# A change to a kernel

A Trainium2 kernel in raw Bass. Each change is traced through the code before it is run; then its result is given, and at the end why.

## The inputs

From the reference program:

~~~python
D_MODEL = 2048
BATCH = 1
SEQ = 256
DEPTH = 2
GRID_W = 64
CTX_LEN = 256
N_MIXERS = 2
N_POOL_LAYERS = (DEPTH + 1) // 2
N_MLA_LAYERS = DEPTH // 2
POOL_WINDOWS = (2, 4, 8, 16)
POOL_GROUPS = len(POOL_WINDOWS)
POOL_GW = D_MODEL // POOL_GROUPS
N_HEADS = 16
Q_LORA = 512
KV_LORA = 512
QK_NOPE = 128
ROPE_DIM = 64
AXIS_DIM = ROPE_DIM // 2
V_DIM = 128
QK_DIM = QK_NOPE + ROPE_DIM
ATTN_SCALE = QK_DIM ** -0.5
ROPE_BASE = 10000.0
Q_BLOCK = 128
D_FF = ((8 * D_MODEL // 3 + 255) // 256) * 256
RMS_EPS = 1e-6
N_MOD = 6
kernel_name = "interleaved_pool_mla_prefix_dit"
_drawn_inputs = setup_inputs
def setup_inputs(seed: int = 0) -> dict:
    key = jax.random.key(seed)
    ks = jax.random.split(key, 18)
    D = D_MODEL
    def nrm(k, shape, scale):
        return jax.random.normal(k, shape, jnp.float32) * scale
    return {
        "x": nrm(ks[0], (BATCH, SEQ, D), 1.0),
        "c": nrm(ks[1], (BATCH, D), 1.0),
        "ctx": nrm(ks[2], (BATCH, CTX_LEN, D), 1.0),
        "c_ctx": nrm(ks[3], (D,), 1.0),
        "ada_w": nrm(ks[4], (DEPTH, D, N_MOD * D), 0.5 * D ** -0.5),
        "ada_b": nrm(ks[5], (DEPTH, N_MOD * D), 0.01),
        "norm_g": 1.0 + nrm(ks[6], (DEPTH, 4, D), 0.05),
        "pool_w": nrm(ks[7], (N_POOL_LAYERS, POOL_GROUPS, POOL_GW, POOL_GW), POOL_GW ** -0.5),
        "pool_scale": 1.0 + nrm(ks[8], (N_POOL_LAYERS, D), 0.1),
        "mla_w_dqkv": nrm(ks[9], (N_MLA_LAYERS, D, Q_LORA + KV_LORA + ROPE_DIM), D ** -0.5),
        "mla_q_norm": 1.0 + nrm(ks[10], (N_MLA_LAYERS, Q_LORA), 0.05),
        "mla_w_uq": nrm(ks[11], (N_MLA_LAYERS, Q_LORA, N_HEADS * QK_DIM), Q_LORA ** -0.5),
        "mla_kv_norm": 1.0 + nrm(ks[12], (N_MLA_LAYERS, KV_LORA), 0.05),
        "mla_w_ukv": nrm(ks[13], (N_MLA_LAYERS, KV_LORA, N_HEADS * (QK_NOPE + V_DIM)), KV_LORA ** -0.5),
        "mla_w_o": nrm(ks[14], (N_MLA_LAYERS, N_HEADS * V_DIM, D), (N_HEADS * V_DIM) ** -0.5),
        "ffn_w1": nrm(ks[15], (DEPTH, D, D_FF), D ** -0.5),
        "ffn_w3": nrm(ks[16], (DEPTH, D, D_FF), D ** -0.5),
        "ffn_w2": nrm(ks[17], (DEPTH, D_FF, D), D_FF ** -0.5),
    }
def setup_inputs(seed=0):
    import zlib
    import numpy as np
    out = dict(_drawn_inputs(seed))
    spreads = {}
    factors = {'mla_q_norm': 8.0, 'mla_kv_norm': 3.955}
    for name, (base, spread) in spreads.items():
        noise = np.random.default_rng([zlib.crc32(name.encode()), seed]).standard_normal(out[name].shape)
        drawn = base * np.exp(spread * noise) if base else spread * noise
        out[name] = __import__('jax').numpy.asarray(drawn.astype(out[name].dtype))
    for name, factor in factors.items():
        out[name] = (out[name] * factor).astype(out[name].dtype)
    return out
~~~

## The kernel

This version passes the check below. Parts that the changes do not touch are left out, as marked.

~~~python
from contextlib import ExitStack
import numpy as np
import concourse.bass as bass
from concourse import mybir
F32 = mybir.dt.float32
F32R = mybir.dt.float32r
ALU = mybir.AluOpType
ACT = mybir.ActivationFunctionType
AX = mybir.AxisListType
P = 128
D = 2048
KT = D // P
SEQ, CTX = 256, 256
TOK = CTX + SEQ
DFF = 5632
# ... lines 16 to 19 left out
LT = LORA // P
# ... lines 21 to 26 left out
RAW_SLOTS = 4
UNIT = 1024
CHUNK = 512
CHUNKS = N_MOD * D // CHUNK
ADA_U = KT * CHUNK // UNIT
FFN_IT = DFF // 256
W_U = KT * 256 // UNIT
W2_U = 2 * D // UNIT
N_TOK = 0
N_ADA0 = N_TOK + 8
N_POOL, M_POOL = N_ADA0 + CHUNKS * ADA_U, 0
N_FFN0, M_FFN0 = N_POOL + 8, M_POOL + 8
ADA_LOOPED = FFN_IT
N_ADA1 = N_FFN0 + FFN_IT * (2 * W_U + W2_U + ADA_U)
N_DQKV, M_DQKV = N_ADA1 + (CHUNKS - ADA_LOOPED) * ADA_U, M_FFN0 + FFN_IT * (2 * W_U + W2_U)
DQKV_U = 4 * 4 + 2
N_HEADS, M_HEADS = N_DQKV + DQKV_U, M_DQKV + DQKV_U
N_WO, M_WO = N_HEADS + 2 * HEADS, M_HEADS + 2 * HEADS
N_FFN1, M_FFN1 = N_WO + 32, M_WO + 32
def program(nc, x, ctx, c, c_ctx, ada_w, ada_b, norm_g, pool_w, pool_scale, w_dqkv, q_norm, w_uq,
            kv_norm, w_ukv, w_o, ffn_w1, ffn_w3, ffn_w2, mats, rope_tables, pool_inv, out):
    stack = ExitStack()
    def sem(name):
        return stack.enter_context(nc.semaphore(name))
# ... lines 51 to 54 left out
    Y_AT, H_AT, U_AT, HC_AT, RAW_AT, SPLIT_AT, MISC_AT = (k * KB for k in (0, 32, 64, 128, 144, 160, 192))
    Y = at("mixer_or_ffn_out", Y_AT, [KT, TOK])
    H = at("stream", H_AT, [KT, TOK])
    U = at("sublayer_in_hilo", U_AT, [2, KT, TOK], F32R)
    HC = at("ffn_hidden_hilo", HC_AT, [2, 2, 2, TOK], F32R)
    RAW = at("raw_units", RAW_AT, [RAW_SLOTS, UNIT])
# ... lines 61 to 68 left out
    COL = misc("scale_gate_cols", [8, 2, KT])
    VEC = misc("param_cols", [P + 2 * 96 + 56])
    SIL = misc("silu_cols", [KT, 32])
    RSTD = misc("rstd", [TOK])
    ACC = misc("square_sum", [TOK])
    SQ = misc("squares", [2, TOK])
    SMALL = misc("softmax_cols", [4, 4])
    ONES = misc("ones", [P])
    assert base + off[0] <= nc.sbuf_usable_end, (off[0], nc.sbuf_usable_end)
    IDENT, SEL, SWAP = MATS[:, 0:P], MATS[:, P:P + 2], MATS[:, P + 2:P + 2 + P]
# ... lines 79 to 82 left out
    TMP = at("norm_tmp", HC_AT, [2, TOK])
# ... lines 84 to 91 left out
    LSQ_KV = at("kv_latent_squares", Y_AT + 18 * KB, [LT, TOK])
# ... lines 93 to 96 left out
    KVL = at("kv_latent_hilo", U_AT, [2, LT, TOK], F32R)
    QL = at("q_latent_hilo", U_AT + 16 * KB, [2, LT, SEQ], F32R)
# ... lines 99 to 101 left out
    V = at("v_hilo", U_AT + 40 * KB, [2, 2, 2, TOK], F32R)
    PT = at("probs_T_hilo", U_AT + 56 * KB, [2, 4, SEQ], F32R)
    KR = at("k_rope_hilo", HC_AT, [2, TOK], F32R)
    PR = at("probs", HC_AT + 4 * KB, [2, 2, TOK])
    QF = at("q_rope_raw", HC_AT + 12 * KB, [SEQ])
    QS = at("q_rope_sin_part", HC_AT + 13 * KB, [SEQ])
    Y1 = at("attn_projected", U_AT + 48 * KB, [KT, SEQ])
    COS, SIN = H[:, 0, 0:SEQ], H[:, 1, 0:SEQ]
    OUTT = at("out_rows", U_AT, [2, D])
    PS = [stack.enter_context(nc.psum_tensor(f"bank{b}", [P, 512], F32)) for b in range(8)]
    raw_full = [sem(f"raw_full{s}") for s in range(RAW_SLOTS)]
    raw_done = [sem(f"raw_done{s}") for s in range(RAW_SLOTS)]
# ... lines 114 to 120 stand in the diff
    col_ready = sem("col_ready")
    out_stored = sem("out_stored")
    def stage_sems(name, *parts):
        return {s: sem(f"{name}_{s}") for s in parts}
    stats = stage_sems("stats", "sq", "acc", "ss", "var", "std", "rstd")
# ... lines 126 to 132 stand in the diff
    norm03, norm10 = norm_stage(3, "t", "h"), norm_stage(4, "t", "hi", "lo")
    norm11, norm12 = norm_stage(5, "t", "h"), norm_stage(6, "t", "hi", "lo")
    norm13 = norm_stage(7, "t", "h")
    pool = {k: sem(f"pool_{k}") for k in ("t", "u", "partial", "s", "m", "d", "hi", "lo", "y")}
    ffn = [{k: sem(f"ffn{l}_{k}") for k in ("silu", "hf", "hi", "lo", "y", "y_free")} for l in range(2)]
    dq = {k: sem(f"dqkv_{k}") for k in ("evac", "sq", "ss", "var", "std", "rstd", "t", "hi", "lo",
                                        "swap", "sin", "cos", "rot", "krhi", "krlo")}
    hd = {k: sem(f"head_{k}") for k in ("qpe", "qn_hi", "qn_lo", "qf", "swap", "sin", "cos", "rot", "qr_hi",
# ... lines 141 to 143 left out
    wo_y = sem("wo_y")
    out_T, out_a, out_b = sem("out_T"), sem("out_a"), sem("out_b")
# ... lines 146 to 148 left out
    def ffn_units(l):
        return 2 * W_U + W2_U + (ADA_U if l == 0 else 0)
    def unit_parts(n, m):
        raw = RAW[:, n % RAW_SLOTS, :]
        slot = m % RAW_SLOTS
        if M_DQKV + 16 <= m < M_DQKV + DQKV_U:
            return [(raw[:, 0:8 * ROPE].rearrange("p (k r) -> p k r", k=8).unsqueeze(2).to_broadcast([P, 8, 2, ROPE]),
                     lambda hl: SPL[:, slot, hl, :].rearrange("p (k h r) -> p k h r", k=8, h=2))]
        if M_HEADS <= m < M_WO and (m - M_HEADS) % 4 < 2:
            cols = raw[:, 0:4 * QK].rearrange("p (k h q) -> p k h q", k=2, h=2)
            def split(hl, lo, hi):
                return SPL[:, slot, hl, 0:4 * QK].rearrange("p (k q) -> p k q", k=2)[:, :, lo:hi].rearrange(
                    "p k (h q) -> p k h q", h=2)
# ... lines 162 to 172 stand in the diff
    def _(sp):
        sp.dma_start(MATS[:, :], mats).then_inc(consts_in, 16)
        def load(n, src, dst=None, rt=0):
            slot = n % RAW_SLOTS
            if n >= RAW_SLOTS:
                sp.wait_ge(raw_done[slot], n // RAW_SLOTS + rt)
            sp.dma_start(RAW[:, slot, :] if dst is None else dst, src).then_inc(raw_full[slot], 16)
# ... lines 180 to 188 stand in the diff
            if n == 1:
                sp.dma_start(ROWS[:, 0, :], norm_g.rearrange("a b (k p) -> (a b k) p", p=P)).then_inc(rows_in, 16)
                for l in range(2):
# ... lines 192 to 198 left out
        with sp.Fori(0, CHUNKS // 2) as i:
            for b in range(2):
                load_chunk(N_ADA0 + b * ADA_U, 0, 2 * i + b, i * (2 * ADA_U // RAW_SLOTS))
        for u in range(8):
            load(N_POOL + u, pool_w[0, u // 2].rearrange("(k p) n -> p k n", p=P)[:, 2 * (u % 2):2 * (u % 2) + 2, :],
                 tiled(N_POOL + u, 2, 512))
        def load_ffn(l, n_base):
# ... lines 206 to 219 stand in the diff
            step = ffn_units(l)
            n = up(n_base, 0)
            with sp.Fori(0, (FFN_IT - 2) // 2) as j:
                for b in range(2):
                    rt = j * (2 * step // RAW_SLOTS)
                    down(up(n + b * step, 2 * j + 1 + b, rt), 2 * j + b, rt)
            n += (FFN_IT - 2) * step
            down(up(n, FFN_IT - 1), FFN_IT - 2)
            down(n + step, FFN_IT - 1)
        load_ffn(0, N_FFN0)
# ... lines 230 to 237 left out
        sp.wait_ge(norm10["hi"], KT)
        sp.wait_ge(norm10["lo"], KT)
# ... lines 240 to 263 left out
    def _(pe):
        def mac3(ps, w_hi, w_lo, x_hi, x_lo, first, last):
            nc.tensor.matmul(ps, w_hi, x_hi, start=first, stop=False)
            nc.tensor.matmul(ps, w_hi, x_lo, start=False, stop=False)
            return nc.tensor.matmul(ps, w_lo, x_hi, start=False, stop=last)
        def split_wait(n, rt=0):
            pe.wait_ge(raw_done[n % RAW_SLOTS], n // RAW_SLOTS + 1 + rt)
        def unit(m):
# ... lines 272 to 291 stand in the diff
        nc.tensor.transpose(PS[4][:, 0:P], ROWS[:, 0, :], IDENT)
        nc.tensor.transpose(PS[4][:, P:P + 96], ROWS[0:96, 1, :], IDENT[0:96, 0:96])
        nc.tensor.transpose(PS[4][:, P + 96:P + 192], ROWS[0:96, 2, :], IDENT[0:96, 0:96])
        nc.tensor.transpose(PS[4][:, S_COL:S_COL + 56], ROWS[0:56, 3, :], IDENT[0:56, 0:56]).then_inc(vec_T, 1)
        for n in range(8):
            full_wait(pe, n)
# ... lines 298 to 300 left out
            for half in range(2):
                for t in range(4):
                    f = (4 * half + t) * P
                    mm = nc.tensor.transpose(PS[2 * (n % 2) + half][:, t * P:(t + 1) * P],
                                             RAW[:, n % RAW_SLOTS, f:f + P], IDENT)
                mm.then_inc(tok_T if half == 0 else raw_done[n % RAW_SLOTS], 1)
        pe.wait_ge(ones_ready, 1)
# ... lines 308 to 311 left out
        def chunk0(n, b, chunk, rt=0, waits=True):
            if waits:
                pe.wait_ge(ada_row, chunk - 1)
            ada_product(n, PS[b], rt)
        def select0(b, chunk, waits=True):
            pe.wait_ge(ada_row, chunk + 1)
            if waits:
                pe.wait_ge(mod_ready, 2 * (chunk - 1))
            ada_select(SQ[:, b, :], PS[2 + b])
        chunk0(N_ADA0, 0, 0, waits=False)
        chunk0(N_ADA0 + ADA_U, 1, 1, waits=False)
# ... lines 323 to 332 left out
        for u in range(8):
            g, m = u // 2, M_POOL + u
            split_wait(N_POOL + u)
            pe.wait_ge(pool["lo"], 2 * (u + 1))
            w_hi, w_lo = unit(m)
# ... lines 338 to 342 left out
            for k2 in range(2):
                kt = 2 * u + k2
                for t in range(4):
                    f = k2 * 512 + t * P
                    mm = mac3(PS[4 * (g % 2) + t][:, :], w_hi[:, f:f + P], w_lo[:, f:f + P],
                              U[:, 0, kt, :], U[:, 1, kt, :], kt % 4 == 0, kt % 4 == 3)
            mm.then_inc(mult_done, 1)
# ... lines 350 to 384 stand in the diff
                for u in range(W2_U):
                    split_wait(n + u, rt)
                    w_hi, w_lo = unit(m + u)
                    for b in range(4):
                        pe.wait_ge(s["y_free"], 16 * i + 4 * u + b + 1)
                        for f2 in range(2):
                            f = f2 * 512 + b * P
                            mm = mac3(PS[4 + b][:, 0:nt], w_hi[:, f:f + P], w_lo[:, f:f + P],
                                      HC[:, slot, 0, f2, 0:nt], HC[:, slot, 1, f2, 0:nt], f2 == 0, f2 == 1)
                        mm.then_inc(s["y"] if b < 3 else mult_done, 1)
            n, m = up(n_base, m_base, 0, first=True)
# ... lines 396 to 407 left out
        for k in range(CHUNKS - ADA_LOOPED):
            chunk = CHUNKS + ADA_LOOPED + k
            pe.wait_ge(ffn[0]["y_free"], 4 + 16 * FFN_IT)
            pe.wait_ge(mod_ready, 2 * chunk)
            ada_product(N_ADA1 + k * ADA_U, PS[4])
            pe.wait_ge(ada_row, chunk + 1)
# ... lines 414 to 416 left out
        for pr in range(4):
            c0, nt = (CTX, SEQ) if pr < 2 else (0, TOK)
            for u in range(4):
# ... lines 420 to 423 left out
                w_hi, w_lo = unit(m)
                for k4 in range(4):
                    kt = 4 * u + k4
                    for a in range(2):
                        f = k4 * 256 + a * P
                        mm = mac3(PS[2 * pr + a][:, 0:nt], w_hi[:, f:f + P], w_lo[:, f:f + P],
# ... lines 430 to 432 left out
        for u in range(2):
            split_wait(N_DQKV + 16 + u)
            w_hi, w_lo = unit(M_DQKV + 16 + u)
            for k8 in range(8):
                kt = 8 * u + k8
                mm = mac3(PS[0][:, :], w_hi[:, k8 * P:k8 * P + P], w_lo[:, k8 * P:k8 * P + P],
# ... lines 439 to 441 left out
        for kt in range(LT):
            nc.tensor.matmul(PS[2][:, 0:SEQ], ONES[:, :], LSQ_Q[:, kt, :], start=kt == 0, stop=kt == LT - 1)
        for kt in range(LT):
            mm = nc.tensor.matmul(PS[3][:, :], ONES[:, :], LSQ_KV[:, kt, :], start=kt == 0, stop=kt == LT - 1)
# ... lines 446 to 448 left out
        def project(pair, m, rt=0, first=False, vslot=0):
# ... lines 450 to 464 left out
            for part in range(3):
                ps = PS[0][:, part * SEQ:(part + 1) * SEQ] if part < 2 else PS[1][:, 0:SEQ]
                for k in range(LT):
                    mm = mac3(ps, cols(k, 0, part), cols(k, 1, part), QL[:, 0, k, :], QL[:, 1, k, :], k == 0, k == LT - 1)
# ... lines 469 to 490 left out
        def scores(pair, a, first=False):
# ... lines 492 to 505 left out
        def weigh(pair, a, vslot, first=False):
            h = 2 * pair + a
            for qt in range(2):
# ... lines 509 to 511 left out
                for j in range(4):
                    mm = nc.tensor.transpose(PS[6 + qt][:, j * P:(j + 1) * P], PR[:, a, qt, j * P:(j + 1) * P], IDENT)
# ... lines 514 to 519 left out
            for j in range(4):
                mm = mac3(PS[1][:, a * SEQ:(a + 1) * SEQ], V[:, vslot, 0, a, j * P:(j + 1) * P],
                          V[:, vslot, 1, a, j * P:(j + 1) * P], PT[:, 0, j, :], PT[:, 1, j, :], j == 0, j == 3)
            mm.then_inc(hd["o"], 1)
        def head_pair(pair, m, vslot, rt=0, first_weigh=False):
# ... lines 525 to 530 left out
        project(0, M_HEADS, first=True)
        scores(0, 0, first=True)
        scores(0, 1, first=True)
# ... lines 534 to 540 left out
        def project_out(n, m, dp, bank, rt=0, waits=True):
            for u in range(4):
# ... lines 543 to 545 left out
                w_hi, w_lo = unit(m + u)
                for k4 in range(4):
                    h = 4 * u + k4
                    for a in range(2):
                        f = k4 * 256 + a * P
                        mm = mac3(PS[bank + a][:, 0:SEQ], w_hi[:, f:f + P], w_lo[:, f:f + P],
# ... lines 552 to 562 left out
        for t in range(2):
            for q in range(4):
                pe.wait_ge(norm13["h"], 4 * q + 4)
                if t == 0 and q == 0:
                    pe.wait_ge(norm13["rstd"], norm13["one0"] + 1)
                for j in range(4):
                    kt = 4 * q + j
                    mm = nc.tensor.transpose(PS[4 * t + q][:, j * P:(j + 1) * P],
                                             H[:, kt, CTX + t * P:CTX + (t + 1) * P], IDENT)
                mm.then_inc(out_T, 1)
    @block.scalar
    def _(act):
        def split_hi(n, m, rt=0, mt=0):
            full_wait(act, n, rt)
            if m >= RAW_SLOTS:
                act.wait_ge(mult_done, m - RAW_SLOTS + 1 + mt * RAW_SLOTS)
            for raw, split in unit_parts(n, m):
                ins = nc.scalar.activation(split(0), raw, ACT.Copy)
            ins.then_inc(hi_ready, 1)
        def copy(dst, src):
            return nc.scalar.activation(dst, src, ACT.Copy)
        def squares(s, src, src_ready, n_tok):
            with act.Fori(0, KT // 2) as j:
                for b in range(2):
# ... lines 587 to 593 stand in the diff
            nc.scalar.activation(RSTD[:, 0:n_tok], ACC[:, 0:n_tok], ACT.Sqrt).then_inc(s["std"], 1)
        def apply_hi(s, l, shift, segs):
            def tile(kt, b):
                act.wait_ge(s["t"], kt + 1)
                for q, c0, w in segs:
                    ins = nc.scalar.activation(U[:, 0, kt, c0:c0 + w], TMP[:, b, c0:c0 + w], ACT.Identity,
                                               bias=MOD[:, l, q, bass.ds(shift * KT + kt, 1)])
                ins.then_inc(s["hi"], 1)
            with act.Fori(0, KT // 2) as j:
# ... lines 603 to 607 left out
        act.wait_ge(sil_zero, 1)
        for q in range(2):
            v = VEC[:, S_COL + (1 - q) * KT:S_COL + (2 - q) * KT]
            nc.scalar.activation(SIL[:, :, q], v, ACT.Silu).then_inc(sil_ready, 1)
# ... lines 612 to 614 left out
            copy(H[:, k:k + 4, (n // 2) * P:(n // 2 + 1) * P],
                 PS[2 * (n % 2)][:, :].rearrange("p (k t) -> p k t", k=4)).then_inc(tok_a, 1)
        act.wait_ge(tok_a, 8)
# ... lines 618 to 649 stand in the diff
        for u in range(8):
            if u < 4:
                split_hi(N_POOL + 4 + u, M_POOL + 4 + u)
            if u % 2 == 1:
                act.wait_ge(mult_done, M_POOL + u + 1)
                g = u // 2
                for t in range(4):
                    kt = 4 * g + t
                    nc.scalar.activation(Y[:, kt, :], PS[4 * (g % 2) + t][:, :], ACT.Copy,
                                         scale=VEC[:, PS_COL + kt:PS_COL + kt + 1]).then_inc(pool["y"], 1)
# ... lines 660 to 693 stand in the diff
        act.wait_ge(norm01["rstd"], norm01["one0"] + 1)
        squares(norm02, lambda kt: H[:, kt, :], norm01["h"], TOK)
        root(norm02, TOK)
        apply_hi(norm02, 0, 3, both)
# ... lines 698 to 704 stand in the diff
        squares(norm03, lambda kt: Y[:, kt, :], None, TOK)
        root(norm03, TOK)
        act.wait_ge(norm03["rstd"], norm03["one0"] + 1)
# ... lines 708 to 710 left out
        for pr in range(4):
# ... lines 712 to 715 left out
            act.wait_ge(mult_done, M_DQKV + 4 * pr + 4)
            for a in range(2):
                dst = CQ[:, 2 * pr + a, :] if pr < 2 else CKV[:, 2 * pr - 4 + a, :]
                nt = SEQ if pr < 2 else TOK
                copy(dst, PS[2 * pr + a][:, 0:nt]).then_inc(dq["evac"], 1)
# ... lines 721 to 723 left out
        act.wait_ge(mult_done, M_DQKV + DQKV_U)
# ... lines 725 to 727 left out
        nc.scalar.activation(RSTD[:, :], ACC[:, :], ACT.Sqrt).then_inc(dq["std"], 1)
# ... lines 729 to 743 left out
        def head_project(pair, m, vslot, rt=0, mt=0, last=False):
# ... lines 745 to 783 left out
        def head_pair(pair, m, vslot, rt=0, mt=0, last=False):
# ... lines 785 to 803 left out
        def out_evac(dp, m, bank, mt=0):
            act.wait_ge(mult_done, m + 4 + mt * RAW_SLOTS)
            for a in range(2):
                kt = 2 * dp + a
                copy(Y1[:, kt, :], PS[bank + a][:, 0:SEQ]).then_inc(wo_y, 1)
        act.wait_ge(hd["pt_lo"], 2 * HEADS)
        with act.Fori(0, 3) as j:
            for b in range(2):
                for u in range(4):
                    split_hi(N_WO + 4 + 4 * b + u, M_WO + 4 + 4 * b + u, j * 2, j * 2)
                out_evac(2 * j + b, M_WO + 4 * b, 2 + 2 * b, j * 2)
        for u in range(4):
# ... lines 816 to 822 stand in the diff
        squares(norm12, lambda kt: H[:, kt, CTX:TOK], norm11["h"], SEQ)
        root(norm12, SEQ)
        apply_hi(norm12, 1, 3, latent)
        run_ffn(1, N_FFN1, M_FFN1, SEQ)
        act.wait_ge(ffn[1]["y_free"], 4 + 16 * FFN_IT)
# ... lines 828 to 834 left out
    def _(dve):
        def split_lo(n, m, rt=0, mt=0):
            dve.wait_ge(hi_ready, m + 1 + mt * RAW_SLOTS)
            for raw, split in unit_parts(n, m):
                ins = nc.vector.tensor_tensor(split(1), raw, split(0).bitcast(F32), ALU.subtract)
            ins.then_inc(raw_done[n % RAW_SLOTS], 1)
# ... lines 841 to 852 stand in the diff
            nc.vector.tensor_scalar(ACC[:, 0:n_tok], PS[7][:, 0:n_tok], 1.0 / D, EPS, ALU.mult, ALU.add).then_inc(s["var"], 1)
            dve.wait_ge(s["std"], s["one0"] + 1)
            nc.vector.reciprocal(RSTD[:, 0:n_tok], RSTD[:, 0:n_tok]).then_inc(s["rstd"], 1)
            dve.wait_ge(s["rstd"], s["one0"] + 1)
        def update(s, src, col, segs, c0, n_tok):
            def product(kt, b, waits=True):
                if waits:
                    dve.wait_ge(s["h"], kt - 1)
                for q, t0, w in segs:
                    o = t0 - c0
                    ins = nc.vector.scalar_tensor_tensor(TMP[:, b, o:o + w], src(kt, o, w), COL[:, col, q, bass.ds(kt, 1)],
                                                         RSTD[:, o:o + w], ALU.mult, ALU.mult)
                ins.then_inc(s["t"], 1)
            def add(kt, b):
                dve.wait_ge(s["t"], kt + 1)
                nc.vector.tensor_tensor(H[:, kt, c0:c0 + n_tok], H[:, kt, c0:c0 + n_tok], TMP[:, b, 0:n_tok],
                                        ALU.add).then_inc(s["h"], 1)
            product(0, 0, waits=False)
            product(1, 1, waits=False)
            add(0, 0)
            with dve.Fori(0, KT // 2 - 1) as j:
                for b in range(2):
                    product(2 * j + 2 + b, b)
                    add(2 * j + 1 + b, 1 - b)
            add(KT - 1, 1)
        def apply(s, l, shift, col, segs, c0):
            def product(kt, b, waits=True):
                if waits:
                    dve.wait_ge(s["lo"], kt - 1)
                for q, t0, w in segs:
                    ins = nc.vector.scalar_tensor_tensor(TMP[:, b, t0:t0 + w], H[:, kt, t0:t0 + w],
# ... lines 884 to 886 left out
            def lo(kt, b):
                dve.wait_ge(s["hi"], kt + 1)
                for q, t0, w in segs:
                    ins = nc.vector.scalar_tensor_tensor(U[:, 1, kt, t0:t0 + w], TMP[:, b, t0:t0 + w],
# ... lines 891 to 906 left out
        def scale_gate(l, part):
            for q in range(2):
# ... lines 909 to 911 left out
                if part % 2 == 0:
                    ins = nc.vector.scalar_tensor_tensor(COL[:, 4 * l + part, q, :], src, 1.0, g, ALU.add, ALU.mult)
                else:
                    ins = nc.vector.tensor_tensor(COL[:, 4 * l + part, q, :], src, g, ALU.mult)
            ins.then_inc(col_ready, 1)
            dve.wait_ge(col_ready, 4 * l + part + 1)
        for n in range(8):
            dve.wait_ge(raw_done[n % RAW_SLOTS], n // RAW_SLOTS + 1)
# ... lines 920 to 931 left out
        def pooled_tile(kt, g):
            for q, t0, w in both:
                ins = nc.vector.scalar_tensor_tensor(TMP[:, 0, t0:t0 + w], H[:, kt, t0:t0 + w],
                                                     COL[:, 0, q, bass.ds(kt, 1)], RSTD[:, t0:t0 + w],
                                                     ALU.mult, ALU.mult)
# ... lines 937 to 943 stand in the diff
            ins.then_inc(pool["m"], 1)
# ... lines 945 to 951 stand in the diff
            with dve.Fori(0, 2) as j:
                for b in range(2):
# ... lines 954 to 962 stand in the diff
        dve.wait_ge(mod_ready, 2 * CHUNKS)
        for part in range(1, 4):
            scale_gate(0, part)
        def run_ffn(l, n_base, m_base, nt):
            s = ffn[l]
            step = ffn_units(l)
            def hidden(m, i, mt):
                for a in range(2):
                    dve.wait_ge(s["silu"], 2 * i + a + 1)
                    dve.wait_ge(mult_done, m + 2 * W_U + mt * RAW_SLOTS)
                    nc.vector.tensor_tensor(SQ[:, a, 0:nt], SQ[:, a, 0:nt], PS[2 + a][:, 0:nt],
                                            ALU.mult).then_inc(s["hf"], 1)
            def hidden_lo(i, slot):
                for a in range(2):
                    dve.wait_ge(s["hf"], 2 * i + a + 1)
# ... lines 978 to 984 stand in the diff
                    mod_columns(1, CHUNKS + i, i, PS[5])
            def add_down(m, i, u, mt=0):
                for b in range(4):
                    if b < 3:
                        dve.wait_ge(s["y"], 3 * (4 * i + u) + b + 1)
                    else:
                        dve.wait_ge(mult_done, m + 1 + mt * RAW_SLOTS)
# ... lines 992 to 1017 stand in the diff
        reciprocal_root(norm02, TOK)
        apply(norm02, 0, 3, 2, both, 0)
        run_ffn(0, N_FFN0, M_FFN0, TOK)
        for k in range(CHUNKS - ADA_LOOPED):
            mod_columns(1, CHUNKS + ADA_LOOPED + k, ADA_LOOPED + k, PS[5])
        prime(N_DQKV, M_DQKV)
# ... lines 1024 to 1035 left out
        nc.vector.tensor_scalar(ACC[:, :], PS[3][:, :], 1.0 / LORA, EPS, ALU.mult, ALU.add).then_inc(dq["var"], 1)
# ... lines 1037 to 1068 left out
        def head_project(pair, m, vslot, rt=0, mt=0, last=False):
# ... lines 1070 to 1114 left out
        def head_pair(pair, m, vslot, rt=0, mt=0, last=False):
# ... lines 1116 to 1127 left out
        head_pair(7, M_HEADS + 28, 1, last=True)
        prime(N_WO, M_WO)
        for a in range(2):
            weigh_lo(HEADS // 2 - 1, a)
        with dve.Fori(0, 3) as j:
            for k in range(8):
# ... lines 1134 to 1140 stand in the diff
        reciprocal_root(norm12, SEQ)
        apply(norm12, 1, 3, 6, latent, CTX)
        run_ffn(1, N_FFN1, M_FFN1, SEQ)
        add_squares(norm13, SEQ)
        reciprocal_root(norm13, SEQ)
        update(norm13, lambda kt, o, w: Y[:, kt, o:o + w], 7, latent, CTX, SEQ)
# ... lines 1147 to 1150 left out
    @block.gpsimd
    def _(gp):
        nc.gpsimd.memset(ONES[:, :], 1.0).then_inc(ones_ready, 1)
# ... lines 1154 to 1165 stand in the diff
                lo, hi = lo + left, hi - right
                dst = (PA, PB)[step % 2]
                if step:
                    gp.wait_ge(pool["partial"], 2 * g * (g - 1) + (kt - 4 * g) * g + step)
                ins = nc.gpsimd.tensor_tensor(dst[:, :, lo:hi], src[:, :, lo - left:hi - left],
                                              src[:, :, lo + right:hi + right], ALU.add)
                ins.then_inc(pool["s"] if step == g else pool["partial"], 1)
                src = dst
        for g in range(4):
# ... lines 1175 to 1186 stand in the diff
        gp.wait_ge(norm01["t"], KT)
        nc.gpsimd.memset(Y[:, :, :], 0.0).then_inc(ffn[0]["y_free"], 4)
        gp.wait_ge(norm03["std"], norm03["one0"] + 1)
        add_squares(norm10, TOK)
        gp.wait_ge(mult_done, M_DQKV + DQKV_U)
        nc.gpsimd.memset(QR[ROPE:P, :, 0, :].bitcast(F32), 0.0).then_inc(hd["qr_zero"], 1)
        nc.gpsimd.memset(QR[0:ROPE, :, 1, :].bitcast(F32), 0.0).then_inc(hd["qr_zero"], 1)
        gp.wait_ge(norm11["std"], norm11["one0"] + 1)
        add_squares(norm12, SEQ)
        gp.wait_ge(mult_done, M_WO + 32)
        nc.gpsimd.memset(Y[:, :, 0:SEQ], 0.0).then_inc(ffn[1]["y_free"], 4)
# ... lines 1198 to 1230 left out
~~~

## The check

Each version is built for the chip and then run in the instruction-level simulator with its race detector on. The run must end, and the outputs must be finite and agree with the reference within bounds. A version can fail by a data race, a semaphore race, a deadlock, NaN or inf, wrong values, a read of memory that it has not written, or a refusal by the build. The simulator fills memory that was never written with NaN and refuses most reads of bytes that still belong to an earlier tile.

## Change 1, to the kernel above

~~~diff
--- before.py
+++ after.py
@@ -114,7 +114,7 @@
     hi_ready = sem("hi_ready")
     mult_done = sem("mult_done")
     consts_in, rows_in, tables_in, pinv_in = sem("consts_in"), sem("rows_in"), sem("tables_in"), sem("pinv_in")
-    ones_ready, sil_zero, pads_zero = sem("ones_ready"), sem("sil_zero"), sem("pads_zero")
+    ones_ready, sil_zero = sem("ones_ready"), sem("sil_zero")
     vec_T, vec_ready, sil_ready = sem("vec_T"), sem("vec_ready"), sem("sil_ready")
     tok_T, tok_a, tok_b = sem("tok_T"), sem("tok_a"), sem("tok_b")
     ada_row, sel_done, mod_ready = sem("ada_row"), sem("sel_done"), sem("mod_ready")
@@ -126,7 +126,7 @@
     def norm_stage(k, *parts):
         s = {p: sem(f"norm{k}_{p}") for p in parts}
         s.update(stats)
-        s.update(sq0=k * KT, acc0=k * (KT + 1), one0=k)
+        s.update(sq0=k * KT, acc0=k * (KT + 2), one0=k)
         return s
     n0 = norm_stage(0)
     norm01, norm02 = norm_stage(1, "t", "h"), norm_stage(2, "t", "hi", "lo")
@@ -162,11 +162,14 @@
             return [(cols[:, :, :, 0:NOPE], lambda hl: split(hl, 0, 2 * NOPE)),
                     (cols[:, :, :, NOPE:QK], lambda hl: split(hl, 2 * NOPE, 2 * QK))]
         return [(raw, lambda hl: SPL[:, slot, hl, :])]
-    def ffn_ahead(l, t, up_only):
+    def ffn_place(l, t):
+        return t + (min(t, ADA_U) if l == 0 else 0)
+    def ffn_ahead(l, t, up_only, last=False):
         size = 2 * W_U + (0 if up_only else W2_U)
         if t + 4 >= size:
-            return ffn_units(l) - (W2_U if up_only else 0) + t + 4 - size
-        return t + 4 + (ADA_U if l == 0 and t + 4 >= W_U else 0)
+            ahead = t + 4 - size
+            return ffn_units(l) - (W2_U if up_only else 0) + (ahead if last else ffn_place(l, ahead))
+        return ffn_place(l, t + 4)
     def full_wait(eng, n, rt=0):
         eng.wait_ge(raw_full[n % RAW_SLOTS], 16 * (n // RAW_SLOTS + 1) + 16 * rt)
     @block.sync
@@ -180,9 +183,11 @@
         def tiled(n, k, w):
             return RAW[:, n % RAW_SLOTS, 0:k * w].rearrange("p (k w) -> p k w", k=k)
         def load_chunk(n, l, chunk, rt=0):
+            for q in range(ADA_U):
+                load_chunk_unit(n + q, l, chunk, q, rt)
+        def load_chunk_unit(n, l, chunk, q, rt=0):
             w = ada_w[l].rearrange("(k p) n -> p k n", p=P)
-            for q in range(ADA_U):
-                load(n + q, w[:, 2 * q:2 * q + 2, bass.ds(chunk * CHUNK, CHUNK)], tiled(n + q, 2, CHUNK), rt)
+            load(n, w[:, 2 * q:2 * q + 2, bass.ds(chunk * CHUNK, CHUNK)], tiled(n, 2, CHUNK), rt)
         for n in range(8):
             src = (ctx if n < 4 else x)[0].rearrange("(t p) d -> t p d", p=P)[(n // 2) % 2]
             load(N_TOK + n, src[:, (n % 2) * UNIT:(n % 2 + 1) * UNIT])
@@ -206,14 +211,12 @@
             w13 = [w[l].rearrange("(k p) n -> p k n", p=P) for w in (ffn_w1, ffn_w3)]
             w2 = ffn_w2[l].rearrange("(f p) n -> p f n", p=P)
             def up(n, i, rt=0):
-                for mat in range(2):
-                    for u in range(W_U):
-                        load(n + u, w13[mat][:, 4 * u:4 * u + 4, bass.ds(i * 256, 256)], tiled(n + u, 4, 256), rt)
-                    n += W_U
-                    if l == 0 and mat == 0:
-                        load_chunk(n, 1, i, rt)
-                        n += ADA_U
-                return n
+                for t in range(2 * W_U):
+                    u, k = t % W_U, n + ffn_place(l, t)
+                    load(k, w13[t // W_U][:, 4 * u:4 * u + 4, bass.ds(i * 256, 256)], tiled(k, 4, 256), rt)
+                    if l == 0:
+                        load_chunk_unit(k + 1, 1, i, t, rt)
+                return n + ffn_place(l, 2 * W_U)
             def down(n, i, rt=0):
                 for u in range(W2_U):
                     load(n + u, w2[:, bass.ds(i * 2, 2), 512 * u:512 * u + 512], tiled(n + u, 2, 512), rt)
@@ -272,20 +275,22 @@
             return SPL[:, m % RAW_SLOTS, 0, :], SPL[:, m % RAW_SLOTS, 1, :]
         def ada_product(n, bank, rt=0):
             for q in range(ADA_U):
-                full_wait(pe, n + q, rt)
-                for k2 in range(2):
-                    kt = 2 * q + k2
-                    g = kt % 4
-                    mm = nc.tensor.matmul(bank[32 * g:32 * g + 32, :], SIL[:, kt, :],
-                                          RAW[:, (n + q) % RAW_SLOTS, k2 * CHUNK:(k2 + 1) * CHUNK],
-                                          start=kt < 4, stop=kt >= KT - 4, tile_position=(0, 32 * g))
-                mm.then_inc(raw_done[(n + q) % RAW_SLOTS], 1)
+                ada_unit(n + q, q, bank, rt)
+        def ada_unit(n, q, bank, rt=0):
+            full_wait(pe, n, rt)
+            for k2 in range(2):
+                kt = 2 * q + k2
+                g = kt % 4
+                mm = nc.tensor.matmul(bank[32 * g:32 * g + 32, :], SIL[:, kt, :],
+                                      RAW[:, n % RAW_SLOTS, k2 * CHUNK:(k2 + 1) * CHUNK],
+                                      start=kt < 4, stop=kt >= KT - 4, tile_position=(0, 32 * g))
+            mm.then_inc(raw_done[n % RAW_SLOTS], 1)
         def ada_select(row, bank):
             for t in range(4):
                 mm = nc.tensor.matmul(bank[:, 2 * t:2 * t + 2], row[:, P * t:P * t + P], SEL, start=True, stop=True)
             mm.then_inc(sel_done, 1)
         def square_sum(s, n_tok):
-            pe.wait_ge(s["acc"], s["acc0"] + KT + 1)
+            pe.wait_ge(s["acc"], s["acc0"] + KT + 2)
             nc.tensor.matmul(PS[7][:, 0:n_tok], ONES[:, :], ACC[:, 0:n_tok], start=True, stop=True).then_inc(s["ss"], 1)
         pe.wait_ge(consts_in, 16)
         pe.wait_ge(rows_in, 16 * 8)
@@ -350,35 +355,34 @@
         def run_ffn(l, n_base, m_base, norm, c0, nt):
             s = ffn[l]
             step = ffn_units(l)
-            def up(n, m, i, rt=0, mt=0, first=False):
+            def up(n, m, i, rt=0, first=False):
                 if not first:
                     pe.wait_ge(s["silu"], 2 * i)
-                for mat in range(2):
-                    if mat == 1 and not first:
+                    if l == 0:
+                        pe.wait_ge(s["y_free"], 4 + 16 * (i - 1))
+                for t in range(2 * W_U):
+                    mat, u = t // W_U, t % W_U
+                    k = n + ffn_place(l, t)
+                    if t == W_U and not first:
                         pe.wait_ge(s["hf"], 2 * i)
-                    for u in range(W_U):
-                        split_wait(n + u, rt)
-                        if first and mat == 0:
-                            pe.wait_ge(norm["lo"], 4 * u + 4)
-                        w_hi, w_lo = unit(m + u)
-                        for k4 in range(4):
-                            kt = 4 * u + k4
-                            for a in range(2):
-                                f = k4 * 256 + a * P
-                                mm = mac3(PS[2 * mat + a][:, 0:nt], w_hi[:, f:f + P], w_lo[:, f:f + P],
-                                          U[:, 0, kt, c0:c0 + nt], U[:, 1, kt, c0:c0 + nt], kt == 0, kt == KT - 1)
-                        mm.then_inc(mult_done, 1)
-                    n, m = n + W_U, m + W_U
-                    if l == 0 and mat == 0:
-                        if not first:
-                            pe.wait_ge(s["y_free"], 4 + 16 * (i - 1))
-                        ada_product(n, PS[4], rt)
-                        n += ADA_U
+                    split_wait(k, rt)
+                    if first and mat == 0:
+                        pe.wait_ge(norm["lo"], 4 * u + 4)
+                    w_hi, w_lo = unit(m + t)
+                    for k4 in range(4):
+                        kt = 4 * u + k4
+                        for a in range(2):
+                            f = k4 * 256 + a * P
+                            mm = mac3(PS[2 * mat + a][:, 0:nt], w_hi[:, f:f + P], w_lo[:, f:f + P],
+                                      U[:, 0, kt, c0:c0 + nt], U[:, 1, kt, c0:c0 + nt], kt == 0, kt == KT - 1)
+                    mm.then_inc(mult_done, 1)
+                    if l == 0:
+                        ada_unit(k + 1, t, PS[4], rt)
                 if l == 0:
                     pe.wait_ge(ada_row, CHUNKS + i + 1)
                     ada_select(ACC[:, :], PS[5])
-                return n, m
-            def down(n, m, i, slot, rt=0, mt=0, ada=True):
+                return n + ffn_place(l, 2 * W_U), m + 2 * W_U
+            def down(n, m, i, slot, rt=0, ada=True):
                 pe.wait_ge(s["lo"], 2 * (i + 1))
                 if l == 0 and ada:
                     pe.wait_ge(mod_ready, 2 * (CHUNKS + i + 2))
@@ -587,7 +591,7 @@
                     kt = 2 * j + b
                     if src_ready is not None:
                         act.wait_ge(src_ready, kt + 1)
-                    act.wait_ge(s["acc"], s["acc0"] + kt)
+                    act.wait_ge(s["acc"], s["acc0"] + kt + 1)
                     nc.scalar.activation(SQ[:, b, 0:n_tok], src(kt), ACT.Square).then_inc(s["sq"], 1)
         def root(s, n_tok):
             act.wait_ge(s["var"], s["one0"] + 1)
@@ -618,32 +622,31 @@
         act.wait_ge(tok_b, 8)
         squares(n0, lambda kt: H[:, kt, :], None, TOK)
         root(n0, TOK)
-        def ada_evac(n, bank, row, rt=0, turn=0):
-            act.wait_ge(raw_done[(n + ADA_U - 1) % RAW_SLOTS], (n + ADA_U - 1) // RAW_SLOTS + 1 + rt)
+        def ada_evac(n, bank, row, rt=0):
+            act.wait_ge(raw_done[n % RAW_SLOTS], n // RAW_SLOTS + 1 + rt)
             copy(row, bank[:, :]).then_inc(ada_row, 1)
         act.wait_ge(n0["std"], n0["one0"] + 1)
         for b in range(2):
-            ada_evac(N_ADA0 + b * ADA_U, PS[b], SQ[:, b, :])
+            ada_evac(N_ADA0 + (b + 1) * ADA_U - 1, PS[b], SQ[:, b, :])
         def evac_pair(j, first_chunk):
             for b in range(2):
                 chunk = first_chunk + 2 * j + b
                 act.wait_ge(sel_done, chunk - 1)
-                ada_evac(N_ADA0 + (first_chunk + b) * ADA_U, PS[b], SQ[:, b, :], j * (2 * ADA_U // RAW_SLOTS))
+                ada_evac(N_ADA0 + (first_chunk + b + 1) * ADA_U - 1, PS[b], SQ[:, b, :], j * (2 * ADA_U // RAW_SLOTS))
         with act.Fori(0, 3) as j:
             evac_pair(j, 2)
         with act.Fori(0, KT // 2) as j:
             for b in range(2):
                 kt = 2 * j + b
                 act.wait_ge(sel_done, 8 + kt - 1)
-                ada_evac(N_ADA0 + (8 + b) * ADA_U, PS[b], SQ[:, b, :], j * (2 * ADA_U // RAW_SLOTS))
+                ada_evac(N_ADA0 + (9 + b) * ADA_U - 1, PS[b], SQ[:, b, :], j * (2 * ADA_U // RAW_SLOTS))
                 act.wait_ge(pool["t"], kt + 1)
-                act.wait_ge(pads_zero, 1)
-                act.wait_ge(pool["d"], kt)
+                act.wait_ge(pool["d"], kt + 1)
                 for q, c0, w in both:
                     ins = nc.scalar.activation(PU[:, q, PAD:PAD + w], TMP[:, 0, c0:c0 + w], ACT.Identity,
                                                bias=MOD[:, 0, q, bass.ds(kt, 1)])
                 ins.then_inc(pool["u"], 1)
-                act.wait_ge(pool["d"], kt + 1)
+                act.wait_ge(pool["d"], kt + 2)
                 copy(U[:, 0, kt, :], PD[:, :]).then_inc(pool["hi"], 1)
         for k in range(4):
             split_hi(N_POOL + k, M_POOL + k)
@@ -660,34 +663,39 @@
         def prime(n, m):
             for k in range(RAW_SLOTS):
                 split_hi(n + k, m + k)
+        def prime_ffn(l, n, m, late=False):
+            early = RAW_SLOTS - (1 if l == 0 else 0)
+            for t in range(early, RAW_SLOTS) if late else range(early):
+                split_hi(n + ffn_place(l, t), m + t)
         def run_ffn(l, n_base, m_base, nt):
             s = ffn[l]
             step = ffn_units(l)
-            def iteration(n, m, i, slot, rt=0, mt=0, up_only=False):
+            def iteration(n, m, i, slot, rt=0, mt=0, up_only=False, last=False):
                 for t in range(W_U):
                     split_hi(n + ffn_ahead(l, t, up_only), m + t + 4, rt, mt)
                 act.wait_ge(s["lo"], 2 * i)
                 act.wait_ge(mult_done, m + W_U + mt * RAW_SLOTS)
                 for a in range(2):
                     nc.scalar.activation(SQ[:, a, 0:nt], PS[a][:, 0:nt], ACT.Silu).then_inc(s["silu"], 1)
+                late = 1 if up_only else 0
+                for t in range(W_U, 2 * W_U - late):
+                    split_hi(n + ffn_ahead(l, t, up_only), m + t + 4, rt, mt)
                 if l == 0:
                     act.wait_ge(mod_ready, 2 * (CHUNKS + i))
-                    ada_evac(n + W_U, PS[4], ACC[:, :], rt)
-                for t in range(W_U, 2 * W_U):
-                    split_hi(n + ffn_ahead(l, t, up_only), m + t + 4, rt, mt)
+                    ada_evac(n + ffn_place(l, 2 * W_U - 1) + 1, PS[4], ACC[:, :], rt)
                 for a in range(2):
                     act.wait_ge(s["hf"], 2 * i + a + 1)
                     copy(HC[:, slot, 0, a, 0:nt], SQ[:, a, 0:nt]).then_inc(s["hi"], 1)
-                if not up_only:
-                    for t in range(2 * W_U, 2 * W_U + W2_U):
-                        split_hi(n + ffn_ahead(l, t, False), m + t + 4, rt, mt)
+                for t in range(2 * W_U - late, 2 * W_U + (0 if up_only else W2_U)):
+                    split_hi(n + ffn_ahead(l, t, up_only, last), m + t + 4, rt, mt)
+            prime_ffn(l, n_base, m_base, late=True)
             iteration(n_base, m_base, 0, 0, up_only=True)
             n, m = n_base + step - W2_U, m_base + 8
             with act.Fori(0, (FFN_IT - 2) // 2) as j:
                 for b in range(2):
                     iteration(n + b * step, m + 12 * b, 2 * j + 1 + b, 1 - b, j * (2 * step // RAW_SLOTS), j * 6)
-            iteration(n + (FFN_IT - 2) * step, m + (FFN_IT - 2) * 12, FFN_IT - 1, 1)
-        prime(N_FFN0, M_FFN0)
+            iteration(n + (FFN_IT - 2) * step, m + (FFN_IT - 2) * 12, FFN_IT - 1, 1, last=True)
+        prime_ffn(0, N_FFN0, M_FFN0)
         act.wait_ge(mod_ready, 2 * CHUNKS)
         squares(norm01, lambda kt: Y[:, kt, :], pool["y"], TOK)
         root(norm01, TOK)
@@ -698,7 +706,7 @@
         run_ffn(0, N_FFN0, M_FFN0, TOK)
         for k in range(CHUNKS - ADA_LOOPED):
             act.wait_ge(mod_ready, 2 * (CHUNKS + ADA_LOOPED + k))
-            ada_evac(N_ADA1 + k * ADA_U, PS[4], ACC[:, :])
+            ada_evac(N_ADA1 + (k + 1) * ADA_U - 1, PS[4], ACC[:, :])
         prime(N_DQKV, M_DQKV)
         act.wait_ge(ffn[0]["y_free"], 4 + 16 * FFN_IT)
         act.wait_ge(mod_ready, 4 * CHUNKS)
@@ -816,7 +824,7 @@
             split_hi(N_WO + 28 + u, M_WO + 28 + u)
         out_evac(6, M_WO + 24, 2)
         out_evac(7, M_WO + 28, 4)
-        prime(N_FFN1, M_FFN1)
+        prime_ffn(1, N_FFN1, M_FFN1)
         squares(norm11, lambda kt: Y1[:, kt, :], wo_y, SEQ)
         root(norm11, SEQ)
         act.wait_ge(norm11["rstd"], norm11["one0"] + 1)
@@ -841,12 +849,12 @@
         def low(dst, src, hi):
             return nc.vector.tensor_tensor(dst, src, hi.bitcast(F32), ALU.subtract)
         def add_squares(s, n_tok):
-            nc.vector.memset(ACC[:, 0:n_tok], 0.0).then_inc(s["acc"], 1)
+            nc.vector.memset(ACC[:, 0:n_tok], 0.0).then_inc(s["acc"], 2)
             with dve.Fori(0, KT // 2) as j:
                 for b in range(2):
                     kt = 2 * j + b
                     dve.wait_ge(s["sq"], s["sq0"] + kt + 1)
-                    dve.wait_ge(s["acc"], s["acc0"] + kt + 1)
+                    dve.wait_ge(s["acc"], s["acc0"] + kt + 2)
                     nc.vector.tensor_tensor(ACC[:, 0:n_tok], ACC[:, 0:n_tok], SQ[:, b, 0:n_tok], ALU.add).then_inc(s["acc"], 1)
         def reciprocal_root(s, n_tok):
             dve.wait_ge(s["ss"], s["one0"] + 1)
@@ -937,7 +945,6 @@
             ins.then_inc(pool["t"], 1)
             dve.wait_ge(pool["s"], kt + 1)
             total = (PA, PB, PA, PB)[g]
-            dve.wait_ge(pool["lo"], kt)
             for q in range(2):
                 ins = nc.vector.tensor_tensor(PD[:, q * SEQ:(q + 1) * SEQ], total[:, q, PAD:PAD + SEQ],
                                               PINV[:, g, :], ALU.mult)
@@ -945,7 +952,7 @@
             dve.wait_ge(pool["m"], kt + 1)
             by_seq = PD[:, :].rearrange("p (q t) -> p q t", q=2)
             nc.vector.tensor_tensor(by_seq, by_seq, PU[:, :, PAD:PAD + SEQ], ALU.subtract).then_inc(pool["d"], 1)
-            dve.wait_ge(pool["d"], kt + 1)
+            dve.wait_ge(pool["d"], kt + 2)
             dve.wait_ge(pool["hi"], kt + 1)
             low(U[:, 1, kt, :], PD[:, :], U[:, 0, kt, :]).then_inc(pool["lo"], 1)
         for g in range(4):
@@ -954,9 +961,14 @@
                     kt = 2 * j + 4 * g + b
                     pooled_tile(kt, g)
                     mod_columns(0, 8 + kt, 8 + kt, PS[2 + b])
+                    dve.wait_ge(pool["lo"], kt + 1)
         def prime(n, m):
             for k in range(RAW_SLOTS):
                 split_lo(n + k, m + k)
+        def prime_ffn(l, n, m, late=False):
+            early = RAW_SLOTS - (1 if l == 0 else 0)
+            for t in range(early, RAW_SLOTS) if late else range(early):
+                split_lo(n + ffn_place(l, t), m + t)
         prime(N_POOL, M_POOL)
         for k in range(4):
             split_lo(N_POOL + 4 + k, M_POOL + 4 + k)
@@ -978,7 +990,7 @@
                     dve.wait_ge(s["hi"], 2 * i + a + 1)
                     low(HC[:, slot, 1, a, 0:nt], SQ[:, a, 0:nt], HC[:, slot, 0, a, 0:nt]).then_inc(s["lo"], 1)
             def up(n, m, i, rt=0, mt=0, up_only=False):
-                for t in range(2 * W_U):
+                for t in range(2 * W_U - (1 if up_only else 0)):
                     split_lo(n + ffn_ahead(l, t, up_only), m + t + 4, rt, mt)
                 hidden(m, i, mt)
                 if l == 0:
@@ -992,26 +1004,28 @@
                     kt = 4 * u + b
                     nc.vector.tensor_tensor(Y[:, kt, 0:nt], Y[:, kt, 0:nt], PS[4 + b][:, 0:nt],
                                             ALU.add).then_inc(s["y_free"], 1)
-            def iteration(n, m, i, slot, rt=0, mt=0):
+            def iteration(n, m, i, slot, rt=0, mt=0, last=False):
                 up(n, m, i, rt, mt)
                 dve.wait_ge(s["y_free"], 4 + 16 * (i - 1))
                 for u in range(W2_U):
                     add_down(m + 2 * W_U + u, i - 1, u, mt)
                     if u == 0:
                         hidden_lo(i, slot)
-                    split_lo(n + ffn_ahead(l, 2 * W_U + u, False), m + 2 * W_U + u + 4, rt, mt)
+                    split_lo(n + ffn_ahead(l, 2 * W_U + u, False, last), m + 2 * W_U + u + 4, rt, mt)
+            prime_ffn(l, n_base, m_base, late=True)
             up(n_base, m_base, 0, up_only=True)
             hidden_lo(0, 0)
+            split_lo(n_base + ffn_ahead(l, 2 * W_U - 1, True), m_base + 2 * W_U + 3)
             n, m = n_base + step - W2_U, m_base + 8
             with dve.Fori(0, (FFN_IT - 2) // 2) as j:
                 for b in range(2):
                     iteration(n + b * step, m + 12 * b, 2 * j + 1 + b, 1 - b, j * (2 * step // RAW_SLOTS), j * 6)
             n, m = n + (FFN_IT - 2) * step, m + (FFN_IT - 2) * 12
-            iteration(n, m, FFN_IT - 1, 1)
+            iteration(n, m, FFN_IT - 1, 1, last=True)
             dve.wait_ge(s["y_free"], 4 + 16 * (FFN_IT - 1))
             for u in range(W2_U):
                 add_down(m + 12 + u, FFN_IT - 1, u)
-        prime(N_FFN0, M_FFN0)
+        prime_ffn(0, N_FFN0, M_FFN0)
         add_squares(norm01, TOK)
         reciprocal_root(norm01, TOK)
         update(norm01, lambda kt, o, w: Y[:, kt, o:o + w], 1, both, 0, TOK)
@@ -1134,7 +1148,7 @@
                 split_lo(N_WO + 4 + k, M_WO + 4 + k, j * 2, j * 2)
         for k in range(28, 32):
             split_lo(N_WO + k, M_WO + k)
-        prime(N_FFN1, M_FFN1)
+        prime_ffn(1, N_FFN1, M_FFN1)
         add_squares(norm11, SEQ)
         reciprocal_root(norm11, SEQ)
         update(norm11, lambda kt, o, w: Y1[:, kt, o:o + w], 5, latent, CTX, SEQ)
@@ -1154,12 +1168,12 @@
         nc.gpsimd.memset(SIL[:, :, :], 0.0).then_inc(sil_zero, 1)
         for buf in (PU, PA, PB):
             ins = nc.gpsimd.memset(buf[:, :, :], 0.0)
-        ins.then_inc(pads_zero, 1)
-        gp.wait_ge(pads_zero, 1)
+        ins.then_inc(pool["d"], 1)
+        gp.wait_ge(pool["d"], 1)
         width = SEQ + 2 * PAD
         def window_sums(kt, g):
             gp.wait_ge(pool["u"], kt + 1)
-            gp.wait_ge(pool["d"], kt)
+            gp.wait_ge(pool["d"], kt + 1)
             lo, hi, src = 0, width, PU
             for step in range(g + 1):
                 left, right = (1, 0) if step == 0 else (1 << (step - 1), 1 << (step - 1))
@@ -1175,12 +1189,12 @@
             with gp.Fori(0, 4) as j:
                 window_sums(j + 4 * g, g)
         def add_squares(s, n_tok):
-            nc.gpsimd.memset(ACC[:, 0:n_tok], 0.0).then_inc(s["acc"], 1)
+            nc.gpsimd.memset(ACC[:, 0:n_tok], 0.0).then_inc(s["acc"], 2)
             with gp.Fori(0, KT // 2) as j:
                 for b in range(2):
                     kt = 2 * j + b
                     gp.wait_ge(s["sq"], s["sq0"] + kt + 1)
-                    gp.wait_ge(s["acc"], s["acc0"] + kt + 1)
+                    gp.wait_ge(s["acc"], s["acc0"] + kt + 2)
                     nc.gpsimd.tensor_tensor(ACC[:, 0:n_tok], ACC[:, 0:n_tok], SQ[:, b, 0:n_tok], ALU.add).then_inc(s["acc"], 1)
         gp.wait_ge(norm01["std"], norm01["one0"] + 1)
         add_squares(norm02, TOK)
~~~

### Trace

1. Hunks in order.
- Semaphores: `pads_zero` dropped. `norm_stage`: `acc0=k * (KT + 2)`.
- `ffn_place`, `ffn_ahead`: raw unit indices of the FFN, with a new `last`.
- Sync: `load_chunk_unit`; `up` interleaves weight and ada units in RAW slots.
- PE: `ada_unit` (PS[4], `raw_done`); `square_sum` waits `KT + 2`.
- PE `run_ffn`: interleaved `up`, earlier `y_free` wait, `mt` dropped.
- ACT: `squares` waits `kt + 1`; `ada_evac` takes the last unit; pool waits on `pool["d"]` move by one.
- ACT: `prime_ffn`, reordered `iteration`, `late` and `last`; three call sites.
- DVE: memset of ACC adds 2; pool `d` and `lo` waits; `prime_ffn`; `up`, `iteration`.
- GpSimd: pads memset increments `pool["d"]`; shifted waits; ACC memset adds 2.

2. `acc` arithmetic. Each stage now adds 2 + 16 = 18 = `KT + 2`, so stage 1 starts at 18 and stage 7 at 126. The adder for kt=0 waits acc0+2 (memset), for kt=15 acc0+17, and PE waits acc0+18. ACT for kt=0 waits acc0+1, met only by the memset; for kt=2 it waits acc0+3, the add of kt=0, which frees SQ[0]. For kt=15 it waits acc0+16, which is the add of kt=13, the last reader of SQ[1]. An increment above 1 on a compute instruction already occurs in `memset(Y...).then_inc(ffn[0]["y_free"], 4)`, so the count form is usable.

3. Can ACT's new wait for the memset deadlock? The memset precedes every `sq` wait in `add_squares`. For norm02 GpSimd needs `norm01["std"]`, which ACT produces in `root(norm01)` before `squares(norm02)`. norm12 likewise needs norm11's std. For norm01 and norm11 DVE first runs `prime_ffn`, whose ACT halves precede `squares`. For norm13 both engines finish `run_ffn` first. The call sites of n0, norm03 and norm10's squares are left out, but none of the printed dependencies reverses. Closed.

4. `pool["d"]`. GpSimd adds 1 after the memsets, and DVE adds 1 per tile, so the value after tile kt is kt+2. ACT writes PU at `kt + 1`: tile 0 needs 1 (pads), tile 7 needs 8, tile 15 needs 16. The copy of PD waits kt+2. `window_sums` waits kt+1, and DVE's `low` waits kt+2. Could a DVE increment reach 1 in place of the pads? DVE's first increment follows `dve.wait_ge(pool["s"], kt + 1)`, and GpSimd makes that only after `gp.wait_ge(pool["d"], 1)`. The two sources are ordered, and the semaphore is not ambiguous.

5. The `lo` wait. The removed line held the PD write of tile kt for lo >= kt. The new line after `mod_columns` waits lo >= kt+1 before the next tile; it is inside the same loop over all g and b, so tile 4g's first write is covered too. ACT's read of PD is covered by `hi` >= kt+1 before `low`. TMP's reuse by tile kt+1 follows `s` >= kt+1, hence `u` >= kt+1. Closed.

6. Unit numbers for l=0: W_U=4, ADA_U=8, W2_U=4, step=20. `ffn_place(0,t)` gives 0,2,...,14, and 16 for t=8. Weights sit at 2t, ada units at 2t+1, and the previous iteration's down units at 16..19. Sync loads in exactly this order and `up` returns n+16. Total: 16 + 21*20 + 4 = 440 = 22*20, so N_ADA1 is kept. For l=1 the place is t. N_FFN0 = 208, a multiple of 4; a pair of iterations advances each raw counter by 10, as `2 * step // RAW_SLOTS` says.
`ffn_ahead`: t=0..3 give 8,10,12,14; t=4..7 give 16..19; t=8..11 give 20,22,24,26, or 20..23 when `last`, where sync's final `down(n + step, ...)` is. For `up_only`, t=4..7 give 16,18,20,22, the weights of `up(1)`.

7. First trip, deadlock question. Units 0,2,4 are split early. Unit 4 reuses slot 0 after DVE splits unit 0, so it loads. Unit 5 needs ada unit 1, done by PE; unit 6 is behind it. Could the late split of unit 6 wait on itself? ACT and DVE reach it after `apply`, so `norm["lo"]` is satisfied; PE runs t=0 (unit 0), ada 1, t=1 (unit 2), ada 3, t=2 (unit 4) without it. Load 5 and 6 then go. Closed.
Then units 8..14: unit 14 is behind load 13, which needs ada 9, which follows t=4 on unit 8, already split. Units 16,18,20: load 19 needs ada 15 after t=7 on unit 14. All these are available without silu or hf, since `first` skips those waits. Unit 22 is behind load 21, which needs ada 17 in `up(1)`. PE enters `up(1)` only after `ada_row`, from ACT's `ada_evac`. ACT puts that split after `ada_evac` and the HC copies; DVE puts it after `hidden`, `mod_columns` and `hidden_lo`. The order of m stays 8..11, 12..15, 16..18, 19 on both, so `hi_ready` counts match.

8. Middle trip i. PE now waits `y_free` >= 4 + 16*(i-1) at the start of `up(i)`, i.e. for `add_down(i-2)` in DVE's iteration i-1. DVE interleaves `split_lo` of units 20,22,24,26 with add_down u=0..3. Loads 21 to 23 replace down units 17 to 19, already split; load 24 replaces unit 20, split at u=0. So three splits need no ada unit. Only unit 26 needs load 25, hence ada unit 21 in the next `up`, and that split stands after add_down u=3, which supplies the awaited count. No cycle. ACT's split of 26 needs `mult_done` >= m+12, down unit u=3, also earlier on PE.
Within the trip, unit 14 needs ada 9 after t=4, whose `hf` >= 2*i came from the previous trip. Down units 17 and 19 need ada 13 and 15, from t=6 and t=7, both ahead of PE's `ada_row` wait. ACT now splits 16..19 before `ada_evac`; neither needs the row.

9. Last trip and l=1. i=21 splits 20..23, each replacing 16..19; no ada unit intervenes. For l=1 `early` is 4, late is empty, and the postponed split is unit 11 with `mult_done` >= m+8, met by the last up unit; PE's `hf` wait lies at t=4 and DVE provides `hidden` before the postponed split.

10. PS[4] during the longer open group. DVE's reads of earlier down results end before the moved `y_free` wait; ACT's evacuation precedes PE's `ada_row` wait, then `up(i+1)`. In the first trip PS[4]'s pool data was read by ACT before norm01, which precedes `norm["lo"]`. Does interleaving W matmuls disturb the partial sums? The Trainium skill's PSUM page says a first-matmul flag clears bits of its own bank and quadrants; W groups use PS[0..3], and the four ada groups use distinct quadrants. `ada_evac` waits unit 15's `raw_done`, attached to the last ada matmul; PE matmuls complete in program order per the skill's TensorE page. The other `ada_evac` calls name `...+ADA_U - 1`, the same unit as before. ACC is rewritten only after `mod_ready`, which follows the earlier select.

11. PE's `up` and `down` lost `mt`. Most callers are left out; the printed one uses `first=True` by keyword. The old bodies printed did not use `mt`, so its removal needs no other count, but a hidden positional argument cannot be checked.

12. Weighing. The riskiest change is the raw ring with PE-released ada slots between weight units; the `late` split and the split after `add_down` u=3 close it. No printed line leaves a race or a wrong index, and the remaining doubt is in the callers left out. The forecast is a pass.

Verdict before the run: it passes the check (chance of passing: 87 in 100).

### Result

The version passed the check.

## Why change 1 passed

A near version deadlocked:

~~~text
DeadlockException: Deadlock detected!
simulate(): machine quiescent with 6 timeline(s) still parked — deadlock:
  Core 0: DVE waits for ACT, ACT waits for SP, SP waits for PE, PE waits for DVE.
  The program has branches, so an instruction said to be still to come may never run.
  Core 0: DVE is stuck at I-9905 (TensorTensor, kernel.py:846): hi_ready (Sem108) is 271 and must be >= 272. ACT I-7168 (Activation, kernel.py:583) would add 1, but comes 1 instruction after I-7167, where ACT is stuck; 106 more instructions would add to it.
[cut]
~~~

From that version to this one:

~~~diff
--- before.py
+++ after.py
@@ -165,8 +165,9 @@
     def ffn_place(l, t):
         return t + (min(t, ADA_U) if l == 0 else 0)
-    def ffn_ahead(l, t, up_only):
+    def ffn_ahead(l, t, up_only, last=False):
         size = 2 * W_U + (0 if up_only else W2_U)
         if t + 4 >= size:
-            return ffn_units(l) - (W2_U if up_only else 0) + ffn_place(l, t + 4 - size)
+            ahead = t + 4 - size
+            return ffn_units(l) - (W2_U if up_only else 0) + (ahead if last else ffn_place(l, ahead))
         return ffn_place(l, t + 4)
     def full_wait(eng, n, rt=0):
@@ -670,5 +671,5 @@
             s = ffn[l]
             step = ffn_units(l)
-            def iteration(n, m, i, slot, rt=0, mt=0, up_only=False):
+            def iteration(n, m, i, slot, rt=0, mt=0, up_only=False, last=False):
                 for t in range(W_U):
                     split_hi(n + ffn_ahead(l, t, up_only), m + t + 4, rt, mt)
@@ -687,5 +688,5 @@
                     copy(HC[:, slot, 0, a, 0:nt], SQ[:, a, 0:nt]).then_inc(s["hi"], 1)
                 for t in range(2 * W_U - late, 2 * W_U + (0 if up_only else W2_U)):
-                    split_hi(n + ffn_ahead(l, t, up_only), m + t + 4, rt, mt)
+                    split_hi(n + ffn_ahead(l, t, up_only, last), m + t + 4, rt, mt)
             prime_ffn(l, n_base, m_base, late=True)
             iteration(n_base, m_base, 0, 0, up_only=True)
@@ -694,5 +695,5 @@
                 for b in range(2):
                     iteration(n + b * step, m + 12 * b, 2 * j + 1 + b, 1 - b, j * (2 * step // RAW_SLOTS), j * 6)
-            iteration(n + (FFN_IT - 2) * step, m + (FFN_IT - 2) * 12, FFN_IT - 1, 1)
+            iteration(n + (FFN_IT - 2) * step, m + (FFN_IT - 2) * 12, FFN_IT - 1, 1, last=True)
         prime_ffn(0, N_FFN0, M_FFN0)
         act.wait_ge(mod_ready, 2 * CHUNKS)
@@ -1004,5 +1005,5 @@
                     nc.vector.tensor_tensor(Y[:, kt, 0:nt], Y[:, kt, 0:nt], PS[4 + b][:, 0:nt],
                                             ALU.add).then_inc(s["y_free"], 1)
-            def iteration(n, m, i, slot, rt=0, mt=0):
+            def iteration(n, m, i, slot, rt=0, mt=0, last=False):
                 up(n, m, i, rt, mt)
                 dve.wait_ge(s["y_free"], 4 + 16 * (i - 1))
@@ -1011,5 +1012,5 @@
                     if u == 0:
                         hidden_lo(i, slot)
-                    split_lo(n + ffn_ahead(l, 2 * W_U + u, False), m + 2 * W_U + u + 4, rt, mt)
+                    split_lo(n + ffn_ahead(l, 2 * W_U + u, False, last), m + 2 * W_U + u + 4, rt, mt)
             prime_ffn(l, n_base, m_base, late=True)
             up(n_base, m_base, 0, up_only=True)
@@ -1021,5 +1022,5 @@
                     iteration(n + b * step, m + 12 * b, 2 * j + 1 + b, 1 - b, j * (2 * step // RAW_SLOTS), j * 6)
             n, m = n + (FFN_IT - 2) * step, m + (FFN_IT - 2) * 12
-            iteration(n, m, FFN_IT - 1, 1)
+            iteration(n, m, FFN_IT - 1, 1, last=True)
             dve.wait_ge(s["y_free"], 4 + 16 * (FFN_IT - 1))
             for u in range(W2_U):
~~~

The easiest place to break is the tail of the last FFN iteration for l=0. Its splits run ahead into final down units that no ada units separate. The line that keeps this right is `(ahead if last else ffn_place(l, ahead))`, with `last=True` passed on ACT and DVE.

Here `n` is 208+16+400 = 624. Sync's final `down` loads 640 to 643 and 644 to 647; `N_ADA1` is 648. With `last`, splits t=8..11 take 644, 645, 646, 647. Without it they take 644, 646, 648, 650.

The near message fits. `m` is 8+8+240 = 256, so t=11 splits m=271 and DVE waits `hi_ready` >= 272, the printed value. ACT likely waits for raw unit 650. Sync loads in order, and load 649 needs `raw_done[1]` >= 162, which means releasing unit 645. Nobody splits 645. PE likely stops in `split_wait` for 645, owed by DVE, which waits on ACT: the printed cycle.

The rule comes from the code and the message: the run-ahead splits must name every weight unit that sync loads, in load order and skipping none, or a slot is never released. Earlier trips keep the doubled spacing because ada units really stand between.

The trace in hindsight. The deciding steps are 6 and 9: "or 20..23 when `last`" and "no ada unit intervenes" name the index that the near run gets wrong. The recounts in steps 6 to 9 hold: 208, 440, ten per pair, unit 26 behind load 25, unit 11 for l=1.

Step 3 is partly false: "The call sites of n0, norm03 and norm10's squares are left out". `squares(n0, ...)` and `squares(norm03, ...)` are both printed on ACT; of the three, only norm10's `squares` call is not.

Step 11 rested on left-out callers; the pass settles that losing `mt` breaks no call. It also settles the moved `y_free` wait and the late splits for the simulator; no chip run is shown.

To carry over. When a ring's unit order is interleaved with units that another engine releases, check the run-ahead index of the last iteration separately: compare each split's unit with the order the loader issues, and find who releases every skipped slot.
